# A change to a kernel

A Trainium2 kernel in raw Bass. Each change is traced through the code before it is run; then its result is given, and at the end why.

## The inputs

From the reference program:

~~~python
D_MODEL = 1024
BATCH = 1
SEQ = 512
DEPTH = 1
CHUNK = 64
Q_BLOCK = 128
FOX_HEADS = 8
FOX_HEAD_DIM = 64
FOX_WIDTH = FOX_HEADS * FOX_HEAD_DIM
DIFF_HEADS = 4
DIFF_HALF_DIM = 64
DIFF_HEAD_DIM = 2 * DIFF_HALF_DIM
DIFF_WIDTH = DIFF_HEADS * DIFF_HEAD_DIM
MIX_WIDTH = FOX_WIDTH + DIFF_WIDTH
IN_COLS = 3 * FOX_WIDTH + FOX_HEADS + 3 * DIFF_WIDTH
PEER_HEADS = 8
PEER_N_KEYS = 128
PEER_N_EXPERTS = PEER_N_KEYS * PEER_N_KEYS
PEER_HALF_DIM = 128
PEER_QUERY_DIM = 2 * PEER_HALF_DIM
PEER_TOPK = 16
PEER_TOKEN_BLOCK = 128
RMS_EPS = 1e-6
kernel_name = "hybrid_fox_diffattn_peer_block"
_drawn_inputs = setup_inputs
def setup_inputs(seed: int = 0) -> dict:
    key = jax.random.key(seed)
    ks = jax.random.split(key, 17)
    f32 = jnp.float32
    n = lambda k, shape, sc: jax.random.normal(k, shape, f32) * sc
    return {
        "x": n(ks[0], (BATCH, SEQ, D_MODEL), 1.0),
        "norm1_g": 1.0 + n(ks[1], (DEPTH, D_MODEL), 0.02),
        "w_in": n(ks[2], (DEPTH, D_MODEL, IN_COLS), D_MODEL ** -0.5),
        "b_f": 2.5 + n(ks[3], (DEPTH, FOX_HEADS), 0.5),
        "lambda_q1": n(ks[4], (DEPTH, DIFF_HALF_DIM), 0.1),
        "lambda_k1": n(ks[5], (DEPTH, DIFF_HALF_DIM), 0.1),
        "lambda_q2": n(ks[6], (DEPTH, DIFF_HALF_DIM), 0.1),
        "lambda_k2": n(ks[7], (DEPTH, DIFF_HALF_DIM), 0.1),
        "subln_g": 1.0 + n(ks[8], (DEPTH, DIFF_HEAD_DIM), 0.02),
        "w_out": n(ks[9], (DEPTH, MIX_WIDTH, D_MODEL), MIX_WIDTH ** -0.5),
        "norm2_g": 1.0 + n(ks[10], (DEPTH, D_MODEL), 0.02),
        "peer_w_q": n(ks[11], (DEPTH, D_MODEL, PEER_HEADS * PEER_QUERY_DIM), D_MODEL ** -0.5),
        "peer_sub_keys": n(ks[12], (DEPTH, PEER_HEADS, 2, PEER_N_KEYS, PEER_HALF_DIM), PEER_HALF_DIM ** -0.5),
        "peer_u": n(ks[13], (DEPTH, PEER_N_EXPERTS, D_MODEL), D_MODEL ** -0.5),
        "peer_v": n(ks[14], (DEPTH, PEER_N_EXPERTS, D_MODEL), 0.5),
        "final_g": 1.0 + n(ks[15], (D_MODEL,), 0.02),
    }
def setup_inputs(seed=0):
    import zlib
    import numpy as np
    out = dict(_drawn_inputs(seed))
    spreads = {}
    factors = {}
    for name, (base, spread) in spreads.items():
        noise = np.random.default_rng([zlib.crc32(name.encode()), seed]).standard_normal(out[name].shape)
        drawn = base * np.exp(spread * noise) if base else spread * noise
        out[name] = __import__('jax').numpy.asarray(drawn.astype(out[name].dtype))
    for name, factor in factors.items():
        out[name] = (out[name] * factor).astype(out[name].dtype)
    return out
~~~

## The kernel

This version passes the check below. Parts that the changes do not touch are left out, as marked.

~~~python
import math
from contextlib import ExitStack
import concourse.bass as bass
from concourse import mybir
F32 = mybir.dt.float32
I32 = mybir.dt.int32
U32 = mybir.dt.uint32
ALU = mybir.AluOpType
ACT = mybir.ActivationFunctionType
AX = mybir.AxisListType.X
P = 128
HALF_BANK = 256
# ... lines 13 to 17 left out
GROUPS = [[0], [1, 2, 3]]
SEQ_TILES = 4
HOST_HEADS = 7
# ... lines 21 to 24 left out
TURN_LAG, VALUES_LAG = 3, 4
JOINS = 3
COLS = 4
# ... lines 28 to 30 left out
EARLY_PLACES = 6
EARLY_SLABS = 18
FORE_PLACES = 4
WARM_UPS = 12
# ... lines 35 to 40 stand in the diff
        return a.reshape(-1, P, a.shape[1]).transpose(1, 0, 2).reshape(P, -1)
    starts = [base + c for base in (0, FOX, 2 * FOX, 3 * FOX + heads, 4 * FOX + heads, 5 * FOX + heads)
              for c in range(0, FOX, HALF_BANK)]
    d = w_out.shape[0]
# ... lines 45 to 48 left out
def build(nc, x, x_cols, gain_cols, first_halves, slabs, f_cols, b_f, lambda_q1, lambda_k1, lambda_q2, lambda_k2, subln_g,
          norm2_g, sub_cols, peer_u, peer_v, peer_uv, final_g, out):
    _, SEQ, D = x.shape
    KC = D // P
    FH = b_f.shape[1]
    HD = lambda_q1.shape[1]
    DH = subln_g.shape[1]
    NDH = D // 2 // DH
    FW = FH * HD
    TILES = SEQ // P
    K1 = P
    PH = sub_cols.shape[1] // (2 * P)
    TOPK = 16
# ... lines 62 to 67 left out
    for kind, base in (("qa", 0), ("ka", FW), ("va", 2 * FW),
                       ("qb", 3 * FW + FH), ("kb", 4 * FW + FH), ("vb", 5 * FW + FH)):
        for c in range(0, FW, SLAB):
            in_kinds.append((kind, base + c, c))
    N_IN, N_OUT = len(in_kinds), (D // BANK) ** 2
# ... lines 73 to 85 left out
    def at_step(g, half, step):
        run = run_of(g, half)
        return run[step] if 0 <= step < len(run) else None
# ... lines 89 to 93 left out
    map_no = {tm: i for i, tm in enumerate(map_list)}
# ... lines 95 to 103 left out
        ps = []
# ... lines 105 to 110 left out
    def share(p):
        kind, tiles = p[0], len(GROUPS[p[1]]) if len(p) > 1 and p[0] != "attend" else 1
        if kind == "attend":
            _, g, half, step = p
            each = (len(items_of(half)) + VALUES_LAG) / (2 * len(items_of(half)))
# ... lines 116 to 125 left out
    def woven(a, b):
        def placed(ps):
            total, at, out = sum(share(p) for p in ps), 0.0, []
            for p in ps:
                at += share(p)
                out.append((at / total, p))
            return out
        return [p for _, p in sorted(placed(a) + placed(b), key=lambda x: x[0])]
    def pieces_of(g):
        tiles, last = GROUPS[g], GROUPS[g][-1]
        ps = [("norm1", g, tiles[0])] if g == 0 else []
# ... lines 137 to 143 left out
        fox, dif = [], []
# ... lines 145 to 149 left out
            fox += [("selq", g, t + 1) for t in tiles[:-1] if s == FH * tiles.index(t) + 2]
            fox += [("mixT", g, t, 0) for t in tiles[:-1] if s == over(t, 0) + 2]
        for s in range(steps_of(g, 1)):
            dif += [("attend", g, 1, s)]
            dif += [("mix", g, t) for t in tiles if s == over(t, 1)]
            dif += [("mixT", g, last, 0)] if s == 2 else []
            dif += [("mixT", g, t, 1) for t in tiles[:-1] if s == over(t, 1) + 3]
        first_out = [("outproj", g, s, t) for s in range(N_OUT // 2) for t in tiles]
        if g == 0:
            ps += woven(fox, keyed) + [("turn", g, VALUE_SLABS[0] - 1), ("lamrow",)]
# ... lines 160 to 166 stand in the diff
                    ps += [("mixT", g, t, 1)]
                ps += [("outproj", g, s, t)]
                if g == 0 and s == N_OUT // 2:
                    ps += [("factors", g)]
                if s == N_OUT - 1 and t == tiles[0]:
                    ps += [("norm2", g, t)]
        ps += [("hT", g, tiles[0])]
        for t in tiles[1:]:
# ... lines 175 to 184 left out
    GRP = TOPK // COLS
    SLOTS = HOST_HEADS * GRP
    GAPS = 2 * COLS + 1
# ... lines 188 to 191 left out
    total, at = sum(share(p) for p in later), 0.0
# ... lines 193 to 203 left out
        for step, p in ((0, ("query", g_late, 2 * hd)), (2, ("query", g_late, 2 * hd + 1)), (4, ("keys", g_late, hd))):
# ... lines 205 to 216 left out
        elif kind in ("forget", "lamrow", "query"):
# ... lines 218 to 246 left out
    with ExitStack() as ctx:
        def sb(name, shape, dt=F32):
            return ctx.enter_context(nc.sbuf_tensor(name, shape, dt))
        def sem(name):
            return ctx.enter_context(nc.semaphore(name))
# ... lines 252 to 261 left out
        qT = store[:, q_at:k_at].rearrange("p (c n) -> p c n", c=KC)
        kv_t = store[:, k_at:k_at + KC * SEQ].rearrange("p (c n) -> p c n", c=KC)
# ... lines 264 to 267 left out
        hn = sb("hn", [P, D])
# ... lines 269 to 275 left out
        mix = mix_mem[:, 0:D]
# ... lines 277 to 293 left out
        selq = mix_mem[:, D:D + FH * P].rearrange("p (a b n) -> p a b n", a=FH // 2, b=2)
        caug = sb("caug", [P, SEQ])
# ... lines 296 to 307 left out
        stat1 = sb("stat1", [P, 3 * later])
        factor_diag = fin[:, 0:later * P]
        factor_rows = fin[:, later * P:2 * later * P]
        ones_block = fin[:, D - P:D]
# ... lines 312 to 318 stand in the diff
        cand = sb("cand", [P, TOPK, TOPK])
        top_v = sb("top_v", [P, TOPK])
        top_p = sb("top_p", [P, TOPK], U32)
        top_hl = sb("top_hl", [P, 2, TOPK], U32)
        onehot = sb("onehot", [P, 2 * TOPK, TOPK])
        cand_w = onehot[:, 0:TOPK, :]
# ... lines 325 to 334 stand in the diff
        slab_mem = [m[:, k * KC * SLAB:(k + 1) * KC * SLAB]
                    for m in (w_ring[:, :, :, :].rearrange("p s c n -> p (s c n)"),
                              v_ring[:, :, :].rearrange("p a b -> p (a b)"),
                              u_ring[:, :, :].rearrange("p a b -> p (a b)")) for k in range(2)]
        assert len(slab_mem) == EARLY_PLACES
        slab_mem += [map_mem[:, k * KC * SLAB:(k + 1) * KC * SLAB] for k in range(2)]
# ... lines 341 to 348 left out
        EARLY_ROWS = len(row_mem) - 4
        row_mem += [store[:, 0:PH * 2 * K1], mix_mem[:, :]]
        RING = len(row_mem)
        row_mem += [m for flat in (w_flat, act_mem) for m in halves_of(flat)]
        FULL_RING = len(row_mem)
        FULL_FROM = LATE_EVERY * LATE_HEADS * COLS + FULL_RING
        place_rows, places = {}, []
        for i in range((HEADS - HOST_HEADS) * TOPK):
            if i < FULL_FROM:
                place = i % RING
            elif i < FULL_FROM + FULL_RING - RING:
                place = RING + i - FULL_FROM
            else:
                place = places[i - FULL_RING]
# ... lines 363 to 368 left out
        sc_b = [bank("sc0"), bank("sc1"), acc[1]]
# ... lines 370 to 387 left out
        pool_const = sem("pool_const")
# ... lines 389 to 397 left out
        selq_ready = sem("selq_ready")
        sc_full, sc_drained = sem("sc_full"), sem("sc_drained")
# ... lines 400 to 402 left out
        squares_in = sem("squares_in")
        c_ready = sem("c_ready")
        tr_full, tr_drained = sem("tr_full"), sem("tr_drained")
        pv_done = sem("pv_done")
# ... lines 407 to 412 stand in the diff
        dot_done = sem("dot_done")
        gelu_done = sem("gelu_done")
        coef_done = sem("coef_done")
        diag_done = sem("diag_done")
# ... lines 417 to 445 left out
        def slab_view(n, sl):
# ... lines 447 to 449 left out
            return w.rearrange("p (c n) -> p c n", c=KC)
        HOSTED = HOST_HEADS * TOPK
        def row_place(n, c):
            i = TOPK * n + c - HOSTED
            return places[i], place_rows[places[i]].index(i) + 1
        def u_row(n, c):
            return row_mem[row_place(n, c)[0]][:, 0:D]
        def v_row(n, c):
# ... lines 458 to 469 stand in the diff
        @block.sync
        def _(sp):
            sp.dma_start(gain_c[:, :], gain_cols).then_inc(g1_in, 16)
            sp.dma_start(xs[:, :], x_cols[0]).then_inc(xt_in, 16)
            def load_slab(n):
                g, sl = slab_order[n]
                place, before = slab_place(n)
# ... lines 477 to 480 left out
                sp.dma_start(slab_mem[place], slabs[sl]).then_inc(slab_in[place], 16)
# ... lines 482 to 499 left out
            sp.dma_start(g2b[:, :], norm2_g.broadcast_to([P, D])).then_inc(gains_in, 16)
# ... lines 501 to 505 left out
            sp.dma_start(gfb[:, :], final_g.rearrange("(a n) -> a n", a=1).broadcast_to([P, D])).then_inc(out_done, 16)
# ... lines 507 to 516 left out
            sp.wait_ge(last_scaled, 1)
            sp.dma_start(out[0, SEQ - P:SEQ, 0:BANK], fin[:, 0:BANK]).then_inc(out_done, 16)
            sp.wait_ge(out_done, 16 * (TILES + 2))
        @block.gpsimd
        def _(pool):
# ... lines 522 to 529 stand in the diff
                                    base=0, pattern=[[-1, P]], channel_multiplier=1).then_inc(pool_const, 1)
            def gather_u(n, c):
                if n or c >= U_RING:
                    pool.wait_ge(dot_done, TOPK * n + c + 1 - U_RING)
# ... lines 534 to 536 left out
            def gather_v(n, c):
                if n or c >= V_RING:
                    pool.wait_ge(v_used, TOPK * n + c + 1 - V_RING)
                nc.gpsimd.indirect_dma_start(
                    out=v_ring[:, c % V_RING, :], out_offset=None, in_=peer_v[0],
                    in_offset=bass.IndirectOffsetOnAxis(ap=eidx[n % 3][:, c:c + 1], axis=0)).then_inc(v_in[c % V_RING], 16)
            def gather_row(n, c):
                place, lap = row_place(n, c)
                if lap > 1:
                    pool.wait_ge(v_used, HOSTED + place_rows[place][lap - 2] + 1)
                elif place == 0:
                    pool.wait_ge(pv_done, len(item_list))
# ... lines 549 to 554 stand in the diff
                nc.gpsimd.indirect_dma_start(
                    out=row_mem[place], out_offset=None, in_=peer_uv,
                    in_offset=bass.IndirectOffsetOnAxis(ap=eidx[n % 3][:, c:c + 1], axis=0)).then_inc(row_in[place], 16)
            def numbers_of(n):
                pool.wait_ge(topk_step, TK * n + TK_IDX)
            numbers_of(0)
            for c in range(COLS):
# ... lines 562 to 564 left out
            for n in range(HOST_HEADS):
                for c in range(TOPK):
                    ahead = TOPK * n + c + COLS
                    if ahead < HOSTED:
# ... lines 569 to 575 stand in the diff
                    gather_row(n, c)
        @block.tensor
        def _(pe):
            def mm_bank(name):
                n = mm_no[name]
                if n >= len(mm):
                    pe.wait_ge(*emptied(MM[n - len(mm)]))
# ... lines 583 to 626 left out
            def piece(kind, *p):
# ... lines 628 to 685 left out
                elif kind == "query":
# ... lines 687 to 691 left out
                    pe.wait_ge(*emptied(("hT", GROUPS[g][-1], 1)))
# ... lines 693 to 713 left out
            def attend(g, half, step):
                if step == 0 and (g, half) == (0, 1):
                    pe.wait_ge(*emptied(("turn", 0, VALUE_SLABS[0] - 1)))
                elif step == 0:
                    pe.wait_ge(*emptied(("project", g, N_IN // 2 * (half + 1) - 1, len(GROUPS[g]) - 1)))
                if half == 0:
                    scores(g, half, step)
                    turned_map(g, half, step)
                else:
# ... lines 723 to 748 stand in the diff
                    k = item_no[(t, it)]
                    if it < FH:
                        pe.wait_ge(exp_done, map_no[(t, it)] + 1)
                    else:
                        pe.wait_ge(comb_done, 2 * (NDH * t + it - FH + 1))
# ... lines 754 to 767 left out
            def values(g, half, step):
                if at_step(g, half, step - VALUES_LAG):
                    t, it = at_step(g, half, step - VALUES_LAG)
# ... lines 771 to 774 left out
                    if g == 0 and it >= FH:
                        pe.wait_ge(*emptied(("project", 0, VALUE_SLABS[(it - FH) * DH // SLAB], 0)))
# ... lines 777 to 783 left out
            def peer_group(n, g0):
                for c in range(g0, g0 + COLS):
                    first = (n == HOST_HEADS or n % PH == 0) and c == 0
                    if first and n == HOST_HEADS:
                        pe.wait_ge(*emptied(MM[MM_HOSTED - 1]))
                        pe.wait_ge(*emptied(next(u for u in reversed(MM) if u[0] not in ON_SCALAR)))
                        pe.wait_ge(sc_drained, len(map_list))
                    elif first:
                        pe.wait_ge(acc_drained, 2 * (n // PH))
                    if first and n // PH == TILES - 1:
                        first = False
# ... lines 795 to 797 left out
                    place, lap = row_place(n, c)
                    pe.wait_ge(row_in[place], 16 * lap)
                    pe.wait_ge(diag_done, TOPK * n + c + 1 - HOSTED)
                    for half in range(2):
                        last = nc.tensor.matmul(acc[half][:, :], diag[:, c % COLS, :], v_row(n, c)[:, half * BANK:(half + 1) * BANK],
                                                start=first, stop=(n % PH == PH - 1 and c == TOPK - 1))
                    last.then_inc(v_used, 1)
# ... lines 805 to 811 stand in the diff
                for grp in range(GRP):
                    for gap in range(GAPS):
                        for p_ in pieces_in(n, grp, gap):
                            piece(*p_)
            for n in range(HOST_HEADS, HEADS):
                for grp in range(GRP):
                    peer_group(n, grp * COLS)
# ... lines 819 to 822 left out
        def _(act):
# ... lines 824 to 830 left out
            def root(dst, src, scale, count=None):
# ... lines 832 to 834 left out
                nc.scalar.activation(dst, src, ACT.Sqrt, scale=scale, bias=eps[:, 0:1]).then_inc(act_norm, 1)
            def norm_rows(kind, t, st):
                nc.scalar.activation(xs[:, :] if t else hn[:, :], h[:, t, :], ACT.Square,
                                     accum_out=stat[:, st:st + 1]).then_inc(squared, 1)
                act.wait_ge(squared, squares[(kind, t)])
                nc.scalar.activation(stat[:, st + 1:st + 2], stat[:, st:st + 1], ACT.Sqrt, scale=1.0 / D,
                                     bias=eps[:, 0:1]).then_inc(act_norm, 1)
# ... lines 842 to 844 left out
            def piece(kind, *p):
# ... lines 846 to 850 left out
                elif kind == "mix":
                    act.wait_ge(pv_done, item_no[(p[1], ITEMS - 1)] + 1)
                    for a in range(NDH):
                        last = nc.scalar.activation(xs[:, a * DH:(a + 1) * DH], o_b[:, a * DH:(a + 1) * DH], ACT.Square,
                                                    accum_out=stat[:, 8 + a:9 + a])
# ... lines 856 to 963 left out
                elif kind == "selq" and p[0]:
                    g, t = p
                    act.wait_ge(c_ready, 2 * (g + 1))
                    if t > 1:
                        act.wait_ge(sc_full, map_no[(t - 2, FH - 1)] + 1)
                    for odd in range(2):
                        own = HD * odd + 32
                        for a in range(FH // 2):
                            last = nc.scalar.activation(selq[own:own + FH, a, t % 2, :], c_all[:, t * P:(t + 1) * P], ACT.Copy,
                                                        scale=ident[0:FH, 2 * a + odd:2 * a + odd + 1])
                        last.then_inc(selq_ready, 1)
                elif kind == "attend":
                    g, half, step = p
                    if at_step(g, half, step - TURN_LAG):
                        t, it = at_step(g, half, step - TURN_LAG)
                        k, nk = item_no[(t, it)], P * (t + 1)
# ... lines 980 to 982 left out
                        nc.scalar.activation(pT[:, k % 2, 0:nk], tr_b[:, 0:nk], ACT.Copy).then_inc(tr_drained, 1)
                    if at_step(g, half, step):
                        t, it = at_step(g, half, step)
                        for m in maps_of(it):
                            k = map_no[(t, m)]
                            act.wait_ge(sc_drained, k + 1)
                            s = s_maps[:, k % S_RING, 0:P * (t + 1)]
                            nc.scalar.activation(s, s, ACT.Exp, scale=-1.0, bias=negmax[t % 2][:, m:m + 1],
                                                 accum_out=rowsum[t % 2][:, m:m + 1]).then_inc(exp_done, 1)
                        if half == 1:
# ... lines 993 to 996 left out
                            act.wait_ge(exp_done, map_no[(t, m2)] + 1)
                            if k >= JOINS:
                                act.wait_ge(tr_full, item_no[((k - JOINS) // NDH, FH + (k - JOINS) % NDH)] + 1)
                            nc.scalar.activation(first_diag[:, k % JOINS, :], ident[:, :], ACT.Copy,
                                                 scale=sums[:, m2:m2 + 1]).then_inc(comb_done, 1)
# ... lines 1002 to 1009 stand in the diff
            def peer_group(n, par, g0):
                gelu(n, par, g0)
                act.wait_ge(coef_done, GRP * n + g0 // COLS + 1)
                for c in range(COLS):
                    act.wait_ge(v_used, TOPK * n + g0 + c + 1 - COLS)
                    nc.scalar.activation(diag[:, c, :], ident[:, :], ACT.Copy,
                                         scale=coef[:, par, g0 + c:g0 + c + 1]).then_inc(diag_done, 1)
            def peer_last(n, par, g0):
                for c in range(g0, g0 + COLS):
                    act.wait_ge(dot_done, TOPK * n + c + 1)
                    nc.scalar.activation(gel[:, par, c:c + 1], hid[:, par, c:c + 1], ACT.Gelu).then_inc(gelu_done, 1)
                    act.wait_ge(coef_done, by_row(n, c))
                    act.wait_ge(v_used, TOPK * n + c + 1 - COLS)
                    nc.scalar.activation(diag[:, c - g0, :], ident[:, :], ACT.Copy,
                                         scale=coef[:, par, c:c + 1]).then_inc(diag_done, 1)
            def fin_last(t):
                nc.scalar.activation(stat[:, 7:8], eps[:, :], ACT.Sqrt)
                act.wait_ge(v_used, PH * TOPK * TILES)
                for half in range(2):
                    if half:
                        act.wait_ge(last_made, 1)
                    nc.scalar.activation(xs[:, half * BANK:(half + 1) * BANK], acc[half][:, :], ACT.Square,
                                         accum_out=stat[:, 8 + half:9 + half]).then_inc(last_squared, 1)
                act.wait_ge(fin_step, FIN * t + 1)
                nc.scalar.activation(stat[:, 7:8], stat[:, 10:11], ACT.Sqrt, scale=1.0 / D, bias=eps[:, 0:1]).then_inc(fin_root, 1)
                act.wait_ge(fin_step, FIN * t + 2)
                nc.scalar.activation(fin[:, 0:BANK], fin[:, 0:BANK], ACT.Copy, scale=fin_inv[:, 0:1]).then_inc(last_scaled, 1)
            def fin_rt(t):
                act.wait_ge(fin_step, FIN * t + 1)
# ... lines 1039 to 1057 stand in the diff
                    if n == HEADS - 1 and grp >= GRP - 2:
                        peer_last(n, n % 2, grp * COLS)
                        continue
                    peer_group(n, n % 2, grp * COLS)
                    if n % PH == 0 and grp == 0:
                        fin_rt(n // PH - 1)
                    if grp == 2 and n + 1 < HEADS:
# ... lines 1065 to 1070 left out
        def _(dve):
# ... lines 1072 to 1192 left out
            def attend(g, half, step):
# ... lines 1194 to 1206 left out
                if half == 0 and at_step(g, half, step - VALUES_LAG):
                    t, it = at_step(g, half, step - VALUES_LAG)
# ... lines 1209 to 1217 left out
            def after_topk(n, k):
                dve.wait_ge(topk_step, TK * n + k)
            def topk_first(n, par):
                dve.wait_ge(*emptied(("keys", n % PH, n // PH)))
                def after(k):
                    after_topk(n, k)
                s1 = [key_sc[:, n, 0:K1], key_sc[:, n, K1:2 * K1]]
                for q in range(2):
                    nc.vector.max(tk_v[:, q, 0:8], s1[q]).then_inc(topk_step, 1)
                for q in range(2):
                    after(q + 1)
                    nc.vector.match_replace(tk_w[:, q, :], tk_v[:, q, 0:8], s1[q], -HUGE).then_inc(topk_step, 1)
                for q in range(2):
                    nc.vector.max_index(tk_i[:, q, 0:8], tk_v[:, q, 0:8], s1[q]).then_inc(topk_step, 1)
                for q in range(2):
                    after(q + 3)
                    nc.vector.max(tk_v[:, q, 8:16], tk_w[:, q, :]).then_inc(topk_step, 1)
                for q in range(2):
                    after(q + 7)
                    nc.vector.max_index(tk_i[:, q, 8:16], tk_v[:, q, 8:16], tk_w[:, q, :]).then_inc(topk_step, 1)
                nc.vector.tensor_tensor(out=cand[:, :, :], in0=tk_v[:, 0, :].unsqueeze(2).broadcast_to([P, TOPK, TOPK]),
                                        in1=tk_v[:, 1, :].unsqueeze(1).broadcast_to([P, TOPK, TOPK]),
                                        op=ALU.add).then_inc(topk_step, 1)
            def topk_second(n, par, part):
                def after(k):
                    after_topk(n, k)
                cf = cand[:, :, :].rearrange("p a b -> p (a b)")
                wf_ = cand_w[:, :, :].rearrange("p a b -> p (a b)")
                if part == 0:
                    after(11)
                    nc.vector.max(top_v[:, 0:8], cf).then_inc(topk_step, 1)
                elif part == 1:
                    after(12)
                    nc.vector.match_replace(wf_, top_v[:, 0:8], cf, -HUGE).then_inc(topk_step, 1)
                    nc.vector.max_index(top_p[:, 0:8], top_v[:, 0:8], cf).then_inc(topk_step, 1)
                elif part == 2:
                    after(13)
                    nc.vector.max(top_v[:, 8:16], wf_).then_inc(topk_step, 1)
                elif part == 3:
# ... lines 1257 to 1305 stand in the diff
                    dve.wait_ge(row_in[place], 16 * lap)
                    nc.vector.tensor_tensor_reduce(out=u_row(n, c), in0=u_row(n, c), in1=hn[:, :],
# ... lines 1308 to 1319 stand in the diff
                if n or c:
                    dve.wait_ge(v_used, TOPK * n + c)
                ht = h[:, n // PH, :]
                nc.vector.scalar_tensor_tensor(out=ht, in0=v_ring[:, c % V_RING, :], scalar=coef[:, par, c:c + 1], in1=ht,
                                               op0=ALU.mult, op1=ALU.add).then_inc(v_used, 1)
            def hn_tile(t):
                ht = h[:, t, :] if isinstance(t, int) else h[:, bass.ds(t, 1), :].rearrange("p a n -> p (a n)")
                rt = rstd2[:, t:t + 1] if isinstance(t, int) else rstd2[:, bass.ds(t, 1)]
                nc.vector.scalar_tensor_tensor(out=hn[:, :], in0=ht, scalar=rt, in1=g2b[:, :], op0=ALU.mult, op1=ALU.mult).then_inc(hn_ready, 1)
                dve.wait_ge(hn_ready, t + 1)
            def fin_last(t):
# ... lines 1331 to 1334 left out
                for half in (1, 0):
# ... lines 1336 to 1338 left out
                    nc.vector.tensor_tensor(out=fin[:, cols], in0=acc[half][:, :], in1=gfb[:, cols], op=ALU.mult).then_inc(last_made, 1)
                dve.wait_ge(last_squared, 2)
                nc.vector.tensor_tensor(out=stat[:, 10:11], in0=stat[:, 8:9], in1=stat[:, 9:10], op=ALU.add).then_inc(fin_step, 1)
                dve.wait_ge(fin_root, t + 1)
                nc.vector.reciprocal(fin_inv[:, :], stat[:, 7:8]).then_inc(fin_step, 1)
                dve.wait_ge(fin_step, FIN * t + 2)
                dve.wait_ge(last_made, 2)
                nc.vector.tensor_scalar(fin[:, BANK:D], fin[:, BANK:D], fin_inv[:, 0:1], None, ALU.mult).then_inc(fin_step, 1)
            def fin_tile(t):
# ... lines 1348 to 1351 left out
                for half in range(2):
                    cols = slice(half * BANK, (half + 1) * BANK)
                    ht = h[:, t, cols] if isinstance(t, int) else h[:, bass.ds(t, 1), cols].rearrange("p a n -> p (a n)")
                    nc.vector.tensor_tensor(out=fin[:, cols], in0=acc[half][:, :], in1=ht, op=ALU.add).then_inc(acc_drained, 1)
                dve.wait_ge(acc_drained, 2 * t + 2)
                nc.vector.tensor_tensor_reduce(out=xs[:, :], in0=fin[:, :], in1=fin[:, :], scale=1.0, scalar=0.0,
                                               op0=ALU.mult, op1=ALU.add, accum_out=stat[:, 6:7]).then_inc(fin_step, 1)
                dve.wait_ge(fin_root, t + 1)
                nc.vector.reciprocal(fin_inv[:, :], stat[:, 7:8]).then_inc(fin_step, 1)
                dve.wait_ge(fin_step, FIN * t + 2)
                nc.vector.scalar_tensor_tensor(out=fin[:, :], in0=fin[:, :], scalar=fin_inv[:, 0:1], in1=gfb[:, :],
                                               op0=ALU.mult, op1=ALU.mult).then_inc(fin_step, 1)
# ... lines 1364 to 1367 left out
            nc.vector.memset(selq[:, :, :, :], 0.0)
            link(nc.vector.memset(caug[:, :], 0.0))
            dve.wait_ge(g1_in, 16)
            dve.wait_ge(xt_in, 16)
            for hf in range(2):
                nc.vector.tensor_tensor(out=actT[:, 4 * hf:4 * hf + 4, 0:P],
# ... lines 1374 to 1380 stand in the diff
                                      half_of(lo // HD).unsqueeze(2).unsqueeze(3).broadcast_to([FH, FH // 2, 2, P]))
            link(nc.vector.tensor_copy(dist[:, :], fin[:, 0:SEQ].bitcast(I32)))
            link(nc.vector.scalar_tensor_tensor(out=dist[:, :], in0=dist[:, :], scalar=-1.0, in1=dist[:, :], op0=ALU.mult, op1=ALU.max))
            link(nc.vector.tensor_scalar(dist[0:CHUNK, SEQ - CHUNK:SEQ], dist[0:CHUNK, SEQ - CHUNK:SEQ], BIG, None, ALU.add))
# ... lines 1385 to 1400 left out
            def later_cols():
# ... lines 1402 to 1404 left out
                for c in range(KC):
                    nc.vector.scalar_tensor_tensor(out=actT[:, c, :].rearrange("p (t n) -> p t n", t=later),
                                                   in0=v_all[:, 1:TILES, c * P:(c + 1) * P], scalar=g1c[:, c:c + 1], in1=rows,
                                                   op0=ALU.mult, op1=ALU.mult).then_inc(cols_ready, 1)
            hn_tile(0)
            topk_all(0, 0)
            later_cols()
            for n in range(HOST_HEADS):
# ... lines 1413 to 1419 stand in the diff
                            topk_second(n + 1, 1 - par, gap)
                        elif gap == GAPS - 1:
# ... lines 1422 to 1436 stand in the diff
                    hn_tile(t)
                for grp in range(GRP):
# ... lines 1439 to 1445 stand in the diff
                    if grp == 0 and n + 1 < HEADS:
                        if n == HOST_HEADS:
                            topk_first(n + 1, 1 - par)
                        for part in range(PARTS):
                            topk_second(n + 1, 1 - par, part)
                    elif grp == 3:
# ... lines 1452 to 1484 left out
~~~

## The check

Each version is built for the chip and then run in the instruction-level simulator with its race detector on. The run must end, and the outputs must be finite and agree with the reference within bounds. A version can fail by a data race, a semaphore race, a deadlock, NaN or inf, wrong values, a read of memory that it has not written, or a refusal by the build. The simulator fills memory that was never written with NaN and refuses most reads of bytes that still belong to an earlier tile.

## Change 1, to the kernel above

~~~diff
--- before.py
+++ after.py
@@ -35,6 +35,7 @@
 S_RING = 6
 LATE_HEADS = 4
 LATE_EVERY = 5
+BEHIND = 2
 FOX = 512
 def weight_slabs(w_in, w_out, peer_w_q, heads):
     def rows(a):
@@ -160,7 +161,11 @@
             ps += woven(dif, [("project", g, s, 0) for s in VALUE_SLABS] + first_out)
         else:
             ps += woven(fox, projections(g, N_IN // 2, N_IN))
-            ps += woven(dif, first_out)
+            at = [dif.index(("mix", g, t)) + 1 for t in tiles]
+            each = len(first_out) // len(tiles)
+            for i in reversed(range(len(tiles))):
+                dif[at[i]:at[i]] = first_out[i * each:(i + 1) * each]
+            ps += dif
         for s in range(N_OUT // 2, N_OUT):
             for t in tiles:
                 if s == N_OUT // 2 and t == last:
@@ -312,7 +317,8 @@
         negmax = [sb(f"negmax{i}", [P, MAPS]) for i in range(2)]
         rowsum = [sb(f"rowsum{i}", [P, MAPS]) for i in range(2)]
         rinv = [sb(f"rinv{i}", [P, MAPS]) for i in range(2)]
-        iota_i = sb("iota_i", [P, 16], I32)
+        place_tags = sb("place_tags", [P, 2, TOPK], U32)
+        place_bits = sb("place_bits", [P, 2, TOPK], U32)
         tk_v = sb("tk_v", [P, 2, TOPK])
         tk_i = sb("tk_i", [P, 2, TOPK], U32)
         tk_w = sb("tk_w", [P, 2, K1])
@@ -325,10 +331,10 @@
         picked = sb("picked", [P, 2, TOPK])
         eidx = [sb(f"eidx{i}", [P, TOPK], I32) for i in range(3)]
         gneg = sb("gneg", [P, 1])
-        gexp = sb("gexp", [P, TOPK])
+        gexp = sb("gexp", [P, 2, TOPK])
+        gate_inv = sb("gate_inv", [P, 2])
         fin_inv = sb("fin_inv", [P, 1])
         gsum = sb("gsum", [P, 1])
-        gate = sb("gate", [P, 2, TOPK])
         hid = sb("hid", [P, 2, TOPK])
         gel = sb("gel", [P, 2, TOPK])
         coef = sb("coef", [P, 2, TOPK])
@@ -407,6 +413,7 @@
         o_drained = sem("o_drained")
         topk_step = sem("topk_step")
         gexp_done = sem("gexp_done")
+        gneg_done = sem("gneg_done")
         u_in = [sem(f"u_in{i}") for i in range(U_RING)]
         v_in = [sem(f"v_in{i}") for i in range(V_RING)]
         row_in = [sem(f"row_in{i}") for i in range(FULL_RING)]
@@ -458,12 +465,15 @@
             return row_mem[row_place(n, c)[0]][:, D:2 * D]
         def by_row(n, c):
             return GRP * n + GRP - 2 + c - (GRP - 2) * COLS + 1
+        def group_at(k):
+            return k // GRP, k // GRP % 2, k % GRP * COLS
         def pieces_in(n, grp, gap):
             return AFTER[(n * GRP + grp) * GAPS + gap]
-        TK = 25
-        TK_IDX = 22
-        TK_NEG = 23
+        TK = 22
+        TK_IDX = 21
         PARTS = 9
+        UNITS = (TOPK << 8, 1 << 8)
+        assert UNITS[1] >= K1
         FIN = 3
         assert PARTS == GAPS
         block = ctx.enter_context(nc.Block())
@@ -522,8 +532,10 @@
             nc.gpsimd.memset(ident[:, :], 0.0).then_inc(pool_const, 1)
             nc.gpsimd.memset(causal[:, :], 0.0).then_inc(pool_const, 1)
             nc.gpsimd.iota(fin[:, 0:SEQ].bitcast(I32), pattern=[[1, SEQ]], base=-(SEQ - P), channel_multiplier=-1).then_inc(pool_const, 1)
-            nc.gpsimd.iota(iota_i[:, :], pattern=[[1, TOPK]], base=0, channel_multiplier=0).then_inc(pool_const, 1)
-            pool.wait_ge(pool_const, 4)
+            for side, unit in enumerate(UNITS):
+                nc.gpsimd.iota(place_tags[:, side, :].bitcast(I32), pattern=[[unit, TOPK]], base=0, channel_multiplier=0).then_inc(pool_const, 1)
+                nc.gpsimd.memset(place_bits[:, side, :].bitcast(I32), (TOPK - 1) * unit).then_inc(pool_const, 1)
+            pool.wait_ge(pool_const, 7)
             nc.gpsimd.affine_select(out=ident[:, :], in_=ident[:, :], compare_op=ALU.not_equal, fill=1.0,
                                     base=0, pattern=[[-1, P]], channel_multiplier=1).then_inc(pool_const, 1)
             nc.gpsimd.affine_select(out=causal[:, SEQ - P:SEQ], in_=causal[:, SEQ - P:SEQ], compare_op=ALU.is_ge, fill=-BIG,
@@ -549,6 +561,7 @@
                 elif place == EARLY_ROWS:
                     pool.wait_ge(mm_full, mm_done(("mixT", TILES - 1, 1)))
                     pool.wait_ge(dot_done, HOSTED)
+                elif place == EARLY_ROWS + 2:
                     pool.wait_ge(v_used, HOSTED)
                 elif place == RING:
                     pool.wait_ge(mm_full, len(MM))
@@ -569,7 +582,10 @@
                         if ahead % TOPK == 0:
                             numbers_of(n + 1)
                         gather_u(ahead // TOPK, ahead % TOPK)
-                    gather_v(n, c)
+                    if TOPK * n + c >= (BEHIND - 1) * COLS:
+                        gather_v(*divmod(TOPK * n + c - (BEHIND - 1) * COLS, TOPK))
+            for i in range(HOSTED - (BEHIND - 1) * COLS, HOSTED):
+                gather_v(*divmod(i, TOPK))
             for n in range(HOST_HEADS, HEADS):
                 numbers_of(n)
                 for c in range(TOPK):
@@ -723,26 +739,34 @@
                     turned_map(g, half, step)
                     scores(g, half, step)
                 values(g, half, step)
+            def pair_scores(g, step):
+                t, first = at_step(g, 0, step)
+                nk, j = P * (t + 1), GROUPS[g].index(t)
+                if first == 0:
+                    pe.wait_ge(selq_ready, 2 * (t + 1))
+                both = [(HD * (m % 2), m // 2, map_no[(t, m)]) for m in (first, first + 1)]
+                for lo, ch, k in both:
+                    if k >= len(sc_b):
+                        pe.wait_ge(sc_drained, k + 1 - len(sc_b))
+                    nc.tensor.matmul(sc_b[k % len(sc_b)][:, 0:nk], qT[lo:lo + HD, ch, j * P:(j + 1) * P], kv_t[lo:lo + HD, ch, 0:nk],
+                                     start=True, stop=False)
+                for lo, ch, k in both:
+                    nc.tensor.matmul(sc_b[k % len(sc_b)][:, 0:nk], selq[lo:lo + 40, ch, t % 2, :], caug[lo:lo + 40, 0:nk],
+                                     start=False, stop=True).then_inc(sc_full, 1)
             def scores(g, half, step):
-                if at_step(g, half, step):
+                if half == 0:
+                    if step % 2 == 0 and at_step(g, half, step):
+                        pair_scores(g, step)
+                elif at_step(g, half, step):
                     t, it = at_step(g, half, step)
                     nk, j = P * (t + 1), GROUPS[g].index(t)
-                    if it == 0:
-                        pe.wait_ge(selq_ready, 2 * (t + 1))
                     for m in maps_of(it):
                         k = map_no[(t, m)]
                         if k >= len(sc_b):
                             pe.wait_ge(sc_drained, k + 1 - len(sc_b))
-                        bk = sc_b[k % len(sc_b)]
-                        if m < FH:
-                            lo, ch = HD * (m % 2), m // 2
-                        else:
-                            lo, ch = HD * ((m - FH) % 2), KC // 2 + (m - FH) // 2
-                        mo = nc.tensor.matmul(bk[:, 0:nk], qT[lo:lo + HD, ch, j * P:(j + 1) * P], kv_t[lo:lo + HD, ch, 0:nk],
-                                              start=True, stop=(m >= FH))
-                        if m < FH:
-                            mo = nc.tensor.matmul(bk[:, 0:nk], selq[lo:lo + 40, m // 2, t % 2, :], caug[lo:lo + 40, 0:nk], start=False, stop=True)
-                        mo.then_inc(sc_full, 1)
+                        lo, ch = HD * ((m - FH) % 2), KC // 2 + (m - FH) // 2
+                        nc.tensor.matmul(sc_b[k % len(sc_b)][:, 0:nk], qT[lo:lo + HD, ch, j * P:(j + 1) * P], kv_t[lo:lo + HD, ch, 0:nk],
+                                         start=True, stop=True).then_inc(sc_full, 1)
             def turned_map(g, half, step):
                 if at_step(g, half, step - TURN_LAG):
                     t, it = at_step(g, half, step - TURN_LAG)
@@ -805,7 +829,7 @@
             pe.wait_ge(zeros_ready, 1)
             for _ in range(WARM_UPS):
                 nc.tensor.matmul(o_b[:, 0:P], map_mem[:, 0:P], map_mem[:, 0:P], start=True, stop=True)
-            pe.wait_ge(pool_const, 6)
+            pe.wait_ge(pool_const, 9)
             for p_ in BEFORE:
                 piece(*p_)
             for n in range(HOST_HEADS):
@@ -1002,8 +1026,12 @@
                             nc.scalar.activation(diag[:, k % JOINS, :], lam_ident, ACT.Copy,
                                                  scale=sums[:, m1:m1 + 1]).then_inc(comb_done, 1)
             def gate_exp(n):
-                act.wait_ge(topk_step, TK * n + TK_NEG)
-                nc.scalar.activation(gexp[:, :], top_v[:, :], ACT.Exp, bias=gneg[:, 0:1], accum_out=gsum[:, 0:1]).then_inc(gexp_done, 1)
+                act.wait_ge(topk_step, TK * n + TK_IDX)
+                nc.scalar.activation(gneg[:, :], top_v[:, 0:1], ACT.Copy, scale=-1.0).then_inc(gneg_done, 1)
+                if n > 1:
+                    act.wait_ge(coef_done, GRP * (n - 1))
+                act.wait_ge(gneg_done, n + 1)
+                nc.scalar.activation(gexp[:, n % 2, :], top_v[:, :], ACT.Exp, bias=gneg[:, 0:1], accum_out=gsum[:, 0:1]).then_inc(gexp_done, 1)
             def gelu(n, par, g0):
                 act.wait_ge(dot_done, TOPK * n + g0 + COLS)
                 nc.scalar.activation(gel[:, par, g0:g0 + COLS], hid[:, par, g0:g0 + COLS], ACT.Gelu).then_inc(gelu_done, 1)
@@ -1039,19 +1067,20 @@
                 nc.scalar.activation(stat[:, 7:8], stat[:, 6:7], ACT.Sqrt, scale=1.0 / D, bias=eps[:, 0:1]).then_inc(fin_root, 1)
             act.wait_ge(eps_ready, 1)
             nc.scalar.activation(fin_inv[:, :], eps[:, :], ACT.Sqrt)
-            act.wait_ge(pool_const, 6)
+            act.wait_ge(pool_const, 9)
             for p_ in BEFORE:
                 piece(*p_)
             gate_exp(0)
             for n in range(HOST_HEADS):
                 for grp in range(GRP):
                     for gap in range(GAPS):
-                        if gap == 2 * COLS - 2:
-                            gelu(n, n % 2, grp * COLS)
+                        if gap == COLS and (n or grp):
+                            gelu(*group_at(GRP * n + grp - 1))
                         for p_ in pieces_in(n, grp, gap):
                             piece(*p_)
                     if grp == 2:
                         gate_exp(n + 1)
+            gelu(*group_at(GRP * HOST_HEADS - 1))
             act.wait_ge(tr_full, len(item_list))
             for n in range(HOST_HEADS, HEADS):
                 for grp in range(GRP):
@@ -1257,49 +1286,40 @@
                     after(15)
                     nc.vector.max_index(top_p[:, 8:16], top_v[:, 8:16], wf_).then_inc(topk_step, 1)
                 elif part == 4:
+                    nc.vector.tensor_tensor(out=tk_i[:, :, :], in0=tk_i[:, :, :], in1=place_tags[:, :, :], op=ALU.bitwise_or).then_inc(topk_step, 1)
                     after(16)
-                    nc.vector.tensor_scalar(top_hl[:, 0, :], top_p[:, :], 4, None, ALU.logical_shift_right).then_inc(topk_step, 1)
-                    nc.vector.tensor_scalar(top_hl[:, 1, :], top_p[:, :], 15, None, ALU.bitwise_and).then_inc(topk_step, 1)
+                    nc.vector.scalar_tensor_tensor(out=top_hl[:, :, :], in0=top_p[:, :].unsqueeze(1).broadcast_to([P, 2, TOPK]), scalar=8,
+                                                   in1=place_bits[:, :, :], op0=ALU.logical_shift_left, op1=ALU.bitwise_and).then_inc(topk_step, 1)
                 elif part == 5:
                     after(18)
-                    nc.vector.tensor_tensor(out=onehot[:, :, :], in0=top_hl[:, :, :].rearrange("p a b -> p (a b)").unsqueeze(2).broadcast_to([P, 2 * TOPK, TOPK]),
-                                            in1=iota_i[:, :].unsqueeze(1).broadcast_to([P, 2 * TOPK, TOPK]),
-                                            op=ALU.is_equal).then_inc(topk_step, 1)
+                    nc.vector.tensor_tensor(out=onehot[:, :, :].bitcast(U32).rearrange("p (a b) c -> p a b c", a=2),
+                                            in0=top_hl[:, :, :].unsqueeze(3).broadcast_to([P, 2, TOPK, TOPK]),
+                                            in1=tk_i[:, :, :].unsqueeze(2).broadcast_to([P, 2, TOPK, TOPK]),
+                                            op=ALU.bitwise_xor).then_inc(topk_step, 1)
                 elif part == 6:
                     after(19)
-                    oh = onehot[:, :, :].rearrange("p (a b) c -> p a b c", a=2)
-                    nc.vector.tensor_tensor(out=oh, in0=oh, in1=tk_i[:, :, :].unsqueeze(2).broadcast_to([P, 2, TOPK, TOPK]),
-                                            op=ALU.mult).then_inc(topk_step, 1)
+                    nc.vector.tensor_reduce(picked[:, :, :].rearrange("p a b -> p (a b)"), onehot[:, :, :].bitcast(U32), AX, ALU.min).then_inc(topk_step, 1)
                 elif part == 7:
                     after(20)
-                    nc.vector.tensor_reduce(picked[:, :, :].rearrange("p a b -> p (a b)"), onehot[:, :, :], AX, ALU.add).then_inc(topk_step, 1)
-                else:
-                    after(21)
                     if n >= 3:
                         dve.wait_ge(v_used, TOPK * (n - 2))
                     nc.vector.scalar_tensor_tensor(out=eidx[n % 3][:, :], in0=picked[:, 0, :], scalar=float(K1), in1=picked[:, 1, :],
                                                    op0=ALU.mult, op1=ALU.add).then_inc(topk_step, 1)
-                    nc.vector.tensor_scalar(gneg[:, :], top_v[:, 0:1], -1.0, None, ALU.mult).then_inc(topk_step, 1)
             def topk_gates(n, par):
-                def after(k):
-                    after_topk(n, k)
                 dve.wait_ge(gexp_done, n + 1)
-                nc.vector.reciprocal(gsum[:, :], gsum[:, :]).then_inc(topk_step, 1)
-                after(24)
-                nc.vector.tensor_scalar(gate[:, par, :], gexp[:, :], gsum[:, 0:1], None, ALU.mult).then_inc(topk_step, 1)
-                after(25)
+                nc.vector.reciprocal(gate_inv[:, par:par + 1], gsum[:, :]).then_inc(topk_step, 1)
+                after_topk(n, 22)
             def dot(n, par, c):
                 dve.wait_ge(u_in[c % U_RING], 16 * (TOPK // U_RING) * n + 16 * (c // U_RING + 1))
                 nc.vector.tensor_tensor_reduce(out=u_ring[:, c % U_RING, :], in0=u_ring[:, c % U_RING, :], in1=hn[:, :],
                                                scale=1.0, scalar=0.0, op0=ALU.mult, op1=ALU.add,
                                                accum_out=hid[:, par, c:c + 1]).then_inc(dot_done, 1)
-            def row_dots(n, par, g0):
-                for c in range(g0, g0 + COLS):
-                    place, lap = row_place(n, c)
-                    dve.wait_ge(row_in[place], 16 * lap)
-                    nc.vector.tensor_tensor_reduce(out=u_row(n, c), in0=u_row(n, c), in1=hn[:, :],
-                                                   scale=1.0, scalar=0.0, op0=ALU.mult, op1=ALU.add,
-                                                   accum_out=hid[:, par, c:c + 1]).then_inc(dot_done, 1)
+            def row_dot(n, par, c):
+                place, lap = row_place(n, c)
+                dve.wait_ge(row_in[place], 16 * lap)
+                nc.vector.tensor_tensor_reduce(out=u_row(n, c), in0=u_row(n, c), in1=hn[:, :],
+                                               scale=1.0, scalar=0.0, op0=ALU.mult, op1=ALU.add,
+                                               accum_out=hid[:, par, c:c + 1]).then_inc(dot_done, 1)
             def last_rows(n, par, g0):
                 for c in range(g0, g0 + COLS):
                     place, lap = row_place(n, c)
@@ -1308,12 +1328,12 @@
                                                    scale=1.0, scalar=0.0, op0=ALU.mult, op1=ALU.add,
                                                    accum_out=hid[:, par, c:c + 1]).then_inc(dot_done, 1)
                     dve.wait_ge(gelu_done, by_row(n, c))
-                    nc.vector.tensor_tensor(out=coef[:, par, c:c + 1], in0=gel[:, par, c:c + 1],
-                                            in1=gate[:, par, c:c + 1], op=ALU.mult).then_inc(coef_done, 1)
+                    nc.vector.scalar_tensor_tensor(out=coef[:, par, c:c + 1], in0=gel[:, par, c:c + 1], scalar=gate_inv[:, par:par + 1],
+                                                   in1=gexp[:, par, c:c + 1], op0=ALU.mult, op1=ALU.mult).then_inc(coef_done, 1)
             def coefs(n, par, g0):
                 dve.wait_ge(gelu_done, GRP * n + g0 // COLS + 1)
-                nc.vector.tensor_tensor(out=coef[:, par, g0:g0 + COLS], in0=gel[:, par, g0:g0 + COLS],
-                                        in1=gate[:, par, g0:g0 + COLS], op=ALU.mult).then_inc(coef_done, 1)
+                nc.vector.scalar_tensor_tensor(out=coef[:, par, g0:g0 + COLS], in0=gel[:, par, g0:g0 + COLS], scalar=gate_inv[:, par:par + 1],
+                                               in1=gexp[:, par, g0:g0 + COLS], op0=ALU.mult, op1=ALU.mult).then_inc(coef_done, 1)
             def add_row(n, par, c):
                 dve.wait_ge(v_in[c % V_RING], 16 * (TOPK // V_RING) * n + 16 * (c // V_RING + 1))
                 dve.wait_ge(coef_done, GRP * n + c // COLS + 1)
@@ -1374,7 +1394,7 @@
                                         in0=xs[:, hf * BANK:(hf + 1) * BANK].rearrange("p (c n) -> p c n", c=4),
                                         in1=g1c[:, 4 * hf:4 * hf + 4].unsqueeze(2).broadcast_to([P, 4, P]),
                                         op=ALU.mult).then_inc(xt_ready, 1)
-            dve.wait_ge(pool_const, 6)
+            dve.wait_ge(pool_const, 9)
             for lo in (0, HD):
                 nc.vector.memset(caug[lo + 32:lo + 40, :], 1.0)
                 nc.vector.tensor_copy(selq[lo:lo + FH, :, :, :],
@@ -1413,7 +1433,7 @@
                 par = n % 2
                 for grp in range(GRP):
                     k = GRP * n + grp
-                    behind = ((k - 1) // GRP, (k - 1) // GRP % 2, (k - 1) % GRP * COLS)
+                    behind = group_at(k - BEHIND)
                     for gap in range(GAPS):
                         c = gap // 2
                         if grp == 1:
@@ -1422,15 +1442,12 @@
                             next_head(n, par, grp)
                         if gap % 2 == 0 and gap < GAPS - 1:
                             dot(n, par, grp * COLS + c)
-                        elif gap < GAPS - 1 and k > 0:
+                        elif gap < GAPS - 1 and k >= BEHIND:
                             if c == 0:
                                 coefs(*behind)
                             add_row(behind[0], behind[1], behind[2] + c)
                         for p_ in pieces_in(n, grp, gap):
                             piece(*p_)
-            coefs(n, par, grp * COLS)
-            for c in range(COLS):
-                add_row(n, par, grp * COLS + c)
             for n in range(HOST_HEADS, HEADS):
                 t, par = n // PH, n % 2
                 if n % PH == 0:
@@ -1439,7 +1456,17 @@
                     if n == HEADS - 1 and grp >= GRP - 2:
                         last_rows(n, par, grp * COLS)
                         continue
-                    row_dots(n, par, grp * COLS)
+                    if n == HOST_HEADS and grp == 0:
+                        for k in range(GRP * HOST_HEADS - BEHIND, GRP * HOST_HEADS):
+                            behind = group_at(k)
+                            coefs(*behind)
+                            for c in range(COLS):
+                                if k == GRP * HOST_HEADS - BEHIND:
+                                    row_dot(n, par, c)
+                                add_row(behind[0], behind[1], behind[2] + c)
+                    else:
+                        for c in range(grp * COLS, grp * COLS + COLS):
+                            row_dot(n, par, c)
                     coefs(n, par, grp * COLS)
                     if n % PH == 0 and grp == 0:
                         fin_tile(t - 1)
~~~

### Trace

1. The diff, hunk by hunk.
- `BEHIND = 2`; group 1's `first_out` is cut into chunks placed after each `mix`.
- `place_tags`, `place_bits` replace `iota_i`; `gexp` gets two slots; `gate_inv` replaces `gate`; semaphore `gneg_done` is new.
- `TK` 25→22, `TK_IDX` 22→21; `pool_const` totals 6→9.
- `gather_row`: the `v_used` wait moves from place `EARLY_ROWS` to `EARLY_ROWS + 2`.
- Pool issues `gather_v` four rows later, with a tail loop.
- PE: `pair_scores` opens two `sc_b` banks.
- ACT: `gate_exp` makes `gneg`; `gelu` moves one group later.
- DVE: top-k decoding by tags and xor-min; `coefs` uses `gate_inv` and `gexp`; adds run two groups behind; the last adds move into the first late group, mixed with `row_dot`.

2. Group 1 pieces. `N_OUT` is 4, so `first_out` has 2·3 = 6 entries, two per tile. Reversed insertion keeps the indices in `at` valid. `("mixT", g, last, 0)` stands at `s == 2`. The definition of `over` is left out, so that each mix lies later cannot be read; slab order and each tile's s order are kept.

3. Do the constants count to 9? Two memsets and one iota, then two iotas and two memsets make 7; two `affine_select` make 9. DVE waits for 9 before it reads `place_tags`. Closed.

4. Is the top-k decode right? Tags are 4096·j and 256·j; indices stay below 128. `top_p` = 16a+b shifted by 8 and masked with 61440 or 3840 gives a<<12 or b<<8. The xor leaves the bare index at the match and at least 256 elsewhere, so `min` picks the index. All values are below 2^24, where the Trainium skill says the Vector engine's fp32 arithmetic is exact. `scalar=8` goes to a bitwise-only instruction with U32 operands; no printed line shows a refusal.

5. Step numbers: `topk_first` ends at 11; parts 0 to 3 reach 16; the or is 17, the shift 18, xor 19, min 20, `eidx` 21, reciprocal 22. The or needs steps 5, 6, 9 and 10, and part 3 already waited for 15. Part 8 does nothing. Closed by `TK = 22`.

6. Can `gate_exp` overwrite live data? `gate_exp(n)` waits `coef_done` for `GRP * (n - 1)`, so head n-2 has read `gexp[n % 2]`. For n+1 = 4 the wait is 12; group 11's coefs run in group 13, while ACT calls it after group 14's pieces, and `gelu(11)` precedes it. `gsum` is read at step 22 of n-1, before step 21 of n. No race and no cycle.

7. `pair_scores`: at step s the second map needs `sc_drained >= s - 1`, so map s-2 must be drained. The first trip needs nothing; at s = 6 it needs 5, all from earlier steps. The two open groups sit in distinct banks, k%3 and (k+1)%3, and each bank sees one row position `lo`. `sc_full` rises in k order after the closing matmuls. FH is 8, so pairs stay inside a tile. Closed.

8. Steady gathers. How many slots has `v_ring`? Its definition is left out, but printed lines bound it. `row_mem` entries have 2D columns for `peer_uv`; `EARLY_ROWS = len(row_mem) - 4`, and the waits split those four into two after `dot_done` (u) and two after `v_used` (v). Two rows of 2D are 4·D, matching the two slabs taken from `v_ring` in `slab_mem`. That gives `V_RING` = 4. The new delay of exactly `(BEHIND - 1) * COLS` agrees: with four slots, row i cannot be gathered before row i-4 is added.

9. A middle trip, i = 40 (k = 10, c = 0): after dot 40, Pool gathers u 44, then v 36, which waits `v_used >= 33`, the add of row 32. In group 10 DVE adds row 32 at gap 1; row 32 was gathered at i = 36. This moves on. First trips: i < 4 gathers no v, and rows 0 to 3 arrive at i = 4 to 7, before group 2 adds them.

10. The last trips. Group 27 adds group 25, rows 100 to 103, so the hosted loop ends with `v_used` = 104. At i = 111 Pool issues `gather_v` for row 107, needing 104; met. Then comes `for i in range(HOSTED - (BEHIND - 1) * COLS, HOSTED)`: row 108 waits `v_used >= 108 + 1 - 4` = 105. That needs the add of row 104.

11. Where is row 104 added? In the late loop at n = 7, grp 0, k = 26: `coefs(*behind)`, then c = 0: `row_dot(n, par, c)` and only afterwards `add_row(...)`. `row_dot(7, 1, 0)` holds DVE at `dve.wait_ge(row_in[place], 16 * lap)`: place 0, lap 1, value 16. Who raises `row_in[0]`? Only `gather_row`, on Pool, and first `gather_row(7, 0)`, after the tail loop and `numbers_of(7)`. So Pool waits for `v_used` 105 from DVE, and DVE waits for `row_in[0]` from Pool.

12. Can another increment break this? PE raises `v_used` only after `row_in` and `diag_done`; the latter needs `coef_done` 29, which DVE issues after all the adds. ACT raises neither semaphore. The old order had no cycle: its adds all preceded `row_dots`. With eight slots row 111 would need just 104 and the loop would run through; the four-row evidence in step 8 speaks against that.

13. Remaining places. The split `gather_row` wait puts `dot_done` 112 before the u places; the v places wait for `v_used` 112. Which half stands first is in left-out lines. The new `scalar_tensor_tensor` in `coefs` computes gel · inverse · gexp, the old product. `eidx` of head n+1 waits `v_used >= 16 * (n - 1)`; with n = 6 that is 80, and group 25 has passed it.

14. Weighing. The arithmetic, step counts and score banks close. The tail at the start of head 7 holds a cycle between Pool and DVE that any schedule meets if `V_RING` is four, as the row layout and the chosen delay indicate. The forecast is a deadlock; the remaining doubt is the unprinted ring size.

Verdict before the run: it deadlocks (chance of passing: 23 in 100).

### Result

The version deadlocked.

~~~text
DeadlockException: Deadlock detected!
simulate(): machine quiescent with 8 timeline(s) still parked — deadlock:
  Core 0: PL waits for PE, PE waits for PL.
  Core 0: PL is stuck at I-1071 (RegisterMove, just before kernel.py:552): v_used (Sem177) is 104 and must be >= 105. PE I-4325 (Matmult, kernel.py:826) would add 1, but comes 2 instructions after I-4323, where PE is stuck; 407 more instructions would add to it.
  Core 0: PE is stuck at I-4323 (EventSemaphore, just before kernel.py:826): row_in0 (Sem159) is 0 and must be >= 16. PL I-1089 (DMACopy, kernel.py:568) would add 16, but comes 10 instructions after I-1071, where PL is stuck; 31 more instructions would add to it.
  Core 0: ACT is stuck at I-6876 (Activation, kernel.py:1037): dot_done (Sem173) is 112 and must be >= 116. DVE I-11949 (ISA, kernel.py:1320) would add 1, but comes 1 instruction after I-9588, where DVE is stuck; 399 more instructions would add to it.
  Core 0: DVE is stuck at I-9588 (CustomDveAnt, kernel.py:1320): row_in0 (Sem159) is 0 and must be >= 16. PL I-1089 (DMACopy, kernel.py:568) would add 16, but comes 10 instructions after I-1071, where PL is stuck; 31 more instructions would add to it.
  Core 0: SP is stuck at I-159 (DMACopy, kernel.py:524): fin_step (Sem179) is 0 and must be >= 3. DVE I-11969 (ISA, kernel.py:1377) would add 1, but comes 104 instructions after I-9588, where DVE is stuck; 11 more instructions would add to it.
~~~

## Trying a fix

Steps 10 and 11 found it: Pool needs `v_used` 105 for row 108, while DVE, at `row_in0` 0 of 16, precedes the add of row 104. The tail needs 108, so `row_dot` must follow all four adds of group 26: move it to group 27.

~~~diff
--- before.py
+++ after.py
@@ -1462,5 +1462,5 @@
                             coefs(*behind)
                             for c in range(COLS):
-                                if k == GRP * HOST_HEADS - BEHIND:
+                                if k == GRP * HOST_HEADS - 1:
                                     row_dot(n, par, c)
                                 add_row(behind[0], behind[1], behind[2] + c)
~~~

Group 26 now adds rows 104 to 107 with no row gather in front, so `v_used` reaches 108 and the tail loop ends. Pool then issues head 7's rows for the dots among group 27's adds. Adding before dotting within group 26 would still stall at 106. The new risk is place 3 needing `v_used` 112, if the left-out `EARLY_ROWS` is below 2; four or more is likely. A hidden race elsewhere also remains possible. Chance of passing: 84 in 100.

The patched version passed the check.

The pass bears out the cause: with the dots moved to group 27, the tail and head 7's first gathers both finish; it was not run on a chip. The patch cures the cycle and gives up the mixing of dots with group 26's adds. Reordering Pool's tail and head 7's gathers is another place to mend. That `EARLY_ROWS` is four or more was a guess at left-out lines; the pass shows only that it is at least 2, since with less the gather into place 3 would stand behind the wait for `v_used` 112, and its dot precedes the add of row 111.

## Why change 1 failed

The rule comes from the code: each engine's program stops at its wait, so two engines deadlock if the increment that each waits for stands behind the other's wait. The message pairs Pool with PE, because PE also raises `v_used` and is also parked at `row_in0`; by step 12 PE's increments come only after DVE's adds, so the increment that Pool needs is the add of row 104. Before the change the last hosted adds all preceded the row dots, so no `gather_v` waited on an add behind a `row_dot`. A chip would hang too; not run.

The trace in hindsight. The forecast was right, for the right cause; steps 10 and 11 decided it.

Step 8 rested on left-out lines: `V_RING` was inferred from slab and row sizes and the chosen delay. The 105 in the message agrees with 4, by 108 + 1 - `V_RING` if row 108 is the one stuck, and rules out eight slots. Step 7 assumed the unprinted numbering of `map_no`. Step 2's `over` and step 13's order of the u and v halves can still not be read from printed lines; the patched version passed with both as they stand.

To carry over. When consumer work is delayed across a phase boundary and interleaved with the next phase's first waits, list the producer's issue order beside the consumer's with the ring size, and check that no gather waits on an add standing behind a later gather's wait.
